# A change to a kernel

A Trainium2 kernel in raw Bass. Each change is traced through the code before it is run; then its result is given, and at the end why.

## The inputs

From the reference program:

~~~python
D_MODEL = 1024
BATCH = 1
SEQ = 512
DEPTH = 2
GRID_W = 64
CTX_LEN = 256
N_MIXERS = 4
GROUP_W = D_MODEL // N_MIXERS
MIX_W = N_MIXERS * GROUP_W
HEAD_DIM = 64
N_FOURIER = GROUP_W // HEAD_DIM
N_DIFF = GROUP_W // HEAD_DIM
DIFF_QK = HEAD_DIM // 2
DIFF_V = HEAD_DIM
N_NA = GROUP_W // HEAD_DIM
NA_KH_MAX = 8
NA_KW = 16
N_GMLP = GROUP_W // HEAD_DIM
CHUNK = 128
D_FF = 2816
CONV_W = 3
ROPE_BASE = 10000.0
Q_BLOCK = 128
EPS = 1e-6
IN_W = GROUP_W + 3 * GROUP_W + 3 * GROUP_W + 2 * GROUP_W
A_HEADS = 8
A_KV_HEADS = 2
A_HEAD_DIM = 64
A_WIDTH = A_HEADS * A_HEAD_DIM
IDX_HEADS = 8
IDX_DIM = 32
TOPK_MAX = 256
ROPE_THETA = 500000.0
ROPE_FRACTION = 4
SC_WIDTH = 512
SC_CONV = 3
RW_HEADS = 8
RW_HEAD_DIM = 64
RW_WIDTH = RW_HEADS * RW_HEAD_DIM
RW_W_LORA = 64
RW_A_LORA = 64
RW_G_LORA = 128
RW_IN = 3 * RW_WIDTH + RW_W_LORA + RW_A_LORA + RW_G_LORA
RW_GN_EPS = 64e-5
N_BRANCH = 3
BRANCH_WIDTH = 512
FFN_CONV = 3
RMS_EPS = 1e-6
POS_OFFSET_MAX = 4096
N_IN = sum(IN_SIZES)
def setup_inputs(seed=0):
    out = dict(first_inputs(seed))
    for name, value in second_inputs(seed + 1).items():
        if name != "x":
            out[name + "_2"] = value
    return out
def setup_inputs(seed=0):
    import zlib
    import numpy as np
    out = dict(_drawn_inputs(seed))
    spreads = {}
    factors = {'g_mix': 4.42,
     'g_ffn': 3.213,
     'diff_qn': 8.0,
     'diff_kn': 8.0,
     'diff_subln': 19.977,
     'na_qn': 8.0,
     'na_kn': 8.0,
     'na_rpb': 44.782,
     'gmlp_norm': 7.207,
     'gmlp_b': 7.324,
     'ffn_conv_b': 3.436,
     'b_gate_2': 7.65,
     'rw_k_k_2': 197.639,
     'rw_ln_w_2': 40.448,
     'rw_ln_b_2': 36.51,
     'norm_ffn_2': 13.396,
     'norm_final_2': 23.195,
     'norm_mix_2': 2.927,
     'rw_r_k_2': 3.626}
    for name, (base, spread) in spreads.items():
        noise = np.random.default_rng([zlib.crc32(name.encode()), seed]).standard_normal(out[name].shape)
        drawn = base * np.exp(spread * noise) if base else spread * noise
        out[name] = jnp.asarray(drawn.astype(out[name].dtype))
    for name, factor in factors.items():
        out[name] = (out[name] * factor).astype(out[name].dtype)
    return out
~~~

## The kernel

This version passes the check below. Parts that the changes do not touch are left out, as marked.

~~~python
from contextlib import ExitStack
import math
import numpy as np
import concourse.bass as bass
from concourse import mybir
F32 = mybir.dt.float32
F32R = mybir.dt.float32r
I32 = mybir.dt.int32
ALU = mybir.AluOpType
ACT = mybir.ActivationFunctionType
AX = mybir.AxisListType.X
MUL, ADD, SUB, MAXO, MINO = ALU.mult, ALU.add, ALU.subtract, ALU.max, ALU.min
P = 128
TL, TC = 512, 256
NEG = -1.0e30
# ... lines 16 to 39 left out
def constant_columns():
    cd, sd = dft(64, 0.125)
    parts = {"ident": np.eye(P, dtype=np.float32), "b32": block_ones(32, 1 / 32), "b64": block_ones(64, 1 / 64),
# ... lines 43 to 48 left out
        parts[name] = m
# ... lines 50 to 55 left out
    parts["win"] = np.tile(np.where(win, 0.0, -NEG).astype(np.float32), (2, 1))
# ... lines 57 to 59 left out
    parts["cos1"] = np.tile(np.cos(ang).T.astype(np.float32), (8, 1))
    parts["sin1"] = np.tile(np.sin(ang).T.astype(np.float32), (8, 1))
    for name, period, half in (("invA", 64, 8), ("invI", 32, 4)):
        inv = (np.float32(500000.0) ** (-np.arange(half, dtype=np.float32) * np.float32(2.0) / np.float32(2 * half)))
# ... lines 64 to 67 left out
        parts[name] = col
# ... lines 69 to 79 left out
    at, cols = {}, 0
    for k, v in parts.items():
        at[k] = (cols, v.shape[1])
# ... lines 83 to 105 left out
    def up(self, *point):
        self.count += 1
        assert self.value.setdefault(point, self.count) == self.count, point
        return self.sem, 1
    def at(self, *point):
        return self.sem, self.value[point] if Counting.over else self.value.get(point, 0)
# ... lines 112 to 118 left out
    def wait_ge(self, *pairs):
        for sem, value in pairs:
            if self.seen.get(sem.name, 0) < value:
                self.seen[sem.name] = value
                self.e.wait_ge(sem, value)
def program(nc, d):
    ctx = ExitStack()
    with ctx:
# ... lines 127 to 129 left out
        def signal(name):
            signals[name] = Signal(sem(name))
            return signals[name]
# ... lines 133 to 144 left out
        adab = sb("adab", [P, 2, 1024])
# ... lines 146 to 148 left out
        _, WH, WL = overlay(("hole_w", [P, 4096 + AR], F32), ("WH", [P, 3, 1024], F32R), ("WL", [P, 3, 1024], F32R))
# ... lines 150 to 159 left out
        def C(name):
            a, n = CONST_AT[name]
            return cst[:, a:a + n]
# ... lines 163 to 166 left out
        def bank(i):
            return ps[:, i, :]
# ... lines 169 to 178 left out
        ada_in = [sem(f"ada{i}") for i in range(2)]
# ... lines 180 to 199 left out
        sum_mm, mod_mm, lin_mm, stat_mm, rot_mm, qk_mm, turn_mm, pv_mm, loc_mm, sub_mm, fed = (
            signal(n) for n in ("sum_mm", "mod_mm", "lin_mm", "stat_mm", "rot_mm", "qk_mm", "turn_mm", "pv_mm", "loc_mm",
                                "sub_mm", "fed"))
        idx_mm, rw_mm = signal("idx_mm"), signal("rw_mm")
        silu_a, mod_a, sq_a, norm_a, h_a, lin_a, head_a, loc_a, soft_a, wt_a, pv_a, sub_a, whi_a, split_a, ffn_a, rope_a, idx_a, rw_a, gate_a = (
            signal(n) for n in ("silu_a", "mod_a", "sq_a", "norm_a", "h_a", "lin_a", "head_a", "loc_a", "soft_a", "wt_a", "pv_a", "sub_a",
                                "whi_a", "split_a", "ffn_a", "rope_a", "idx_a", "rw_a", "gate_a"))
# ... lines 207 to 214 stand in the diff
                for g in list(flight):
                    if next(g, None) is None:
                        flight.remove(g)
                if u is not None and next(u, None) is not None:
                    flight.append(u)
# ... lines 220 to 239 left out
        def gpsimd_squares(e, w, tag, k, segs, buf, nbuf, *ready):
            for i, (x, _, n, _) in enumerate(segs):
                if not square_by_act(k, i):
# ... lines 243 to 246 left out
                    e.tensor_tensor(buf(s)[:, 0:n], x[:, k, :], x[:, k, :], MUL).then_inc(*sq_g.up(tag, k, i))
        def tensor_squares(e, w, tag, k, segs, buf, *ready):
            for i, (x, _, n, _) in enumerate(segs):
                w.wait_ge((sq_a if square_by_act(k, i) else sq_g).at(tag, k, i), *ready)
                e.matmul(bank(6 + i)[:, 0:n], C("ones"), buf(k * len(segs) + i)[:, 0:n], start=k == 0,
                         stop=k == 7).then_inc(*sum_mm.up(tag, k, i))
        def scalar_inverse_root(e, w, tag, segs, r, *ready):
            for i, (_, _, n, _) in enumerate(segs):
                w.wait_ge(sum_mm.at(tag, 7, len(segs) - 1), *ready)
                e.activation(r(i)[:, 0:n], bank(6 + i)[:, 0:n], ACT.Ln, bias=C("e6")).then_inc(*norm_a.up("ln", tag, i))
            for i, (_, _, n, _) in enumerate(segs):
                w.wait_ge(norm_a.at("ln", tag, i))
                e.activation(r(i)[:, 0:n], r(i)[:, 0:n], ACT.Exp, scale=-0.5).then_inc(*norm_a.up("inv", tag, i))
        def sync_start(e, w):
            e.dma_start(cst[:, :], d["const"]).then_inc(in_const, 16)
            e.dma_start(vec[:, :], d["vecs"]).then_inc(in_vec, 16)
            e.dma_start(XL[:, :, :], d["xT"]).then_inc(in_x, 16)
            e.dma_start(XC[:, :, :], d["ctxT"]).then_inc(in_ctx, 16)
            e.dma_start(small[:, 0:16], d["cond"]).then_inc(in_cond, 16)
            e.dma_start(lamv, d["lam"]).then_inc(in_lam, 16)
            e.dma_start(bsr, d["gmlp_bs"]).then_inc(in_lam, 16)
            for i in range(8):
                load(e, w, ("ada", 0, i), d["wada"][0, i], 2048, [(mod_mm, (0, i, "part"))])
# ... lines 270 to 273 left out
        def tensor_mod_parts(e, w, li, i, pr, *free):
            w.wait_ge(silu_a.at(), silu_g.at(), *free)
            for b in range(2):
# ... lines 277 to 283 left out
                mm.then_inc(*mod_mm.up(li, i + b, "part"))
        def scalar_mod(e, w, li, i, pr):
            w.wait_ge(mod_mm.at(li, i, "part"), mod_mm.at(li, i + 1, "part"))
            if (li, i) >= (0, 4):
                w.wait_ge(mod_mm.at(li - (i < 4), i - 4 if i >= 4 else i + 20))
            e.activation(modp[:, i // 2 % 2, :], pr, ACT.Copy).then_inc(*mod_a.up(li, i))
        def tensor_mod_sum(e, w, li, i, pr, *free):
            w.wait_ge(mod_a.at(li, i), (in_const, 16), *free)
            for j in range(4):
                mm = e.matmul(pr[:, 2 * j:2 * j + 2], modp[:, i // 2 % 2, 128 * j:128 * j + 128], C("sel"), start=True, stop=True)
            mm.then_inc(*mod_mm.up(li, i))
        def vector_mod(e, w, li, i, pr):
            MOD, GM, GF = mods(li)
            w.wait_ge(mod_mm.at(li, i), (in_vec, 16))
            bb = vc("b_ada", 48 * li + 2 * i, 4).rearrange("p (j o) -> p j o", o=1).to_broadcast([P, 4, 2])
            e.tensor_tensor(MOD[:, 2 * i:2 * i + 4, :], pr[:, 0:8].rearrange("p (j s) -> p j s", s=2), bb,
                            ADD).then_inc(*mod_v.up(li, i))
            if i in (6, 22):
                dst, src, g = (GM, MOD[:, 8:16, :], "g_mix") if i == 6 else (GF, MOD[:, 32:40, :], "g_ffn")
                gb = vc(g, 8 * li, 8).rearrange("p (j o) -> p j o", o=1).to_broadcast([P, 8, 2])
                w.wait_ge(mod_v.at(li, i))
                e.scalar_tensor_tensor(out=dst, in0=src, scalar=1.0, in1=gb, op0=ADD, op1=MUL).then_inc(*mod_v.up(li, g))
        def tensor_start(e, w):
            for k in range(8):
                tensor_squares(e, w, (0, "mix"), k, segs_of(0), sq_buf0, (in_const, 16))
            for m in range(5):
                if m < 4:
                    tensor_mod_parts(e, w, 0, 2 * m, bank(m % 2), *([mod_a.at(0, 2 * m - 4)] if m >= 2 else []))
                if m:
                    tensor_mod_sum(e, w, 0, 2 * m - 2, bank(2 + m % 2), *([mod_v.at(0, 2 * m - 6)] if m >= 3 else []))
        def scalar_start(e, w):
            w.wait_ge((in_cond, 16))
            w.wait_ge(silu_g.at())
# ... lines 317 to 322 left out
        def gpsimd_start(e, w):
            e.memset(silp[:, :, :], 0.0).then_inc(*silu_g.up())
# ... lines 325 to 333 left out
        def vector_mix_norm(e, w, l):
# ... lines 335 to 340 left out
            for k in range(8):
                w.wait_ge(norm_a.at("inv", (l, "mix"), 0))
# ... lines 343 to 347 left out
            e.tensor_tensor(tiny[:, 84:85], tiny[:, 83:84], tiny[:, 82:83], SUB).then_inc(*lam_v.up(l, "diff"))
            w.wait_ge(lam_v.at(l, "diff"))
# ... lines 350 to 355 left out
        def gpsimd_mix_norm(e, w, l):
            for k in range(8):
                w.wait_ge(norm_a.at("inv", (l, "mix"), 1))
# ... lines 359 to 361 left out
                e.tensor_tensor(u, XC[:, k, :], tmp1(1)[:, 0:256], MUL).then_inc(*u_g.up((l, "mix"), k, 1))
        def scalar_mix_norm(e, w, l):
            MOD, GM, _ = mods(l)
            scalar_inverse_root(e, w, (l, "mix"), mix_segs(l), tmp1, *mix_x_ready(l))
            w.wait_ge(lam_v.at(l, "dot"))
            e.activation(tiny[:, 82:84], tiny[:, 80:82], ACT.Exp).then_inc(*norm_a.up("lam", l))
            w.wait_ge(mod_v.at(l, "g_mix"))
            for k in range(8):
                for i, (_, h, n, s) in enumerate(mix_segs(l)):
                    w.wait_ge((u_g if i else u_v).at((l, "mix"), k, i))
# ... lines 372 to 402 left out
        def h_read(l):
            p, u = len(proj_units(l)) - 1, proj_units(l)[-1]
            return lin_mm.at(l, p, u[3][-1])
# ... lines 406 to 413 left out
        def tensor_project(e, w, l):
# ... lines 415 to 422 left out
            def unit(p, kind, gi, j, parts):
# ... lines 424 to 450 left out
                sq, pr, ones = tmp1(2 + p % 3), two(2), C("b32" if kind[0] == "d" else "b64")
# ... lines 452 to 492 left out
        def scalar_project(e, w, l):
            turns = proj_turns(l)
            def unit(p, kind, gi, j, parts):
# ... lines 496 to 504 left out
                if kind == "u":
                    w.wait_ge(lin_mm.at(l, p, 0))
                    e.activation(PF[:, c, 0:n], two(turns.index((p, 0)) % 2)[:, 0:n], ACT.Gelu_apprx_tanh).then_inc(*lin_a.up(l, p, 0))
                    return
                sq = tmp1(2 + p % 3)[:, 0:n]
                w.wait_ge(lin_v.at(l, p))
                e.activation(sq, PF[:, c, 0:n], ACT.Square).then_inc(*head_a.up("sq", l, p))
# ... lines 512 to 514 left out
                e.activation(sq, two(2)[:, 0:n], ACT.Ln, bias=C("e6")).then_inc(*head_a.up("ln", l, p))
                w.wait_ge(head_a.at("ln", l, p))
                e.activation(sq, sq, ACT.Exp, scale=-0.5).then_inc(*head_a.up("inv", l, p))
            pipeline([unit(p, *u) for p, u in enumerate(proj_units(l))])
            table(e, EXP)
        def gpsimd_project(e, w, l):
            def unit(p, kind, gi, j, parts):
# ... lines 522 to 529 left out
                e.tensor_tensor(x, x, C("cos1"), MUL).then_inc(*rot_g.up(l, p))
# ... lines 531 to 533 left out
            e.tensor_tensor(TB2, C("win").rearrange("p (o x) -> p o x", o=1).to_broadcast([P, 60, 64]), TB2, SUB).then_inc(*tb_g.up(l))
# ... lines 535 to 540 left out
        DIAG = [hcf[:, 1536 + 128 * i:1664 + 128 * i] for i in range(2)]
        def att_units(l):
            qts = [(i, "lat") for i in range(4)] + ([(i, "ctx") for i in range(2)] if l == 0 else [])
            groups = [(jt, *q) for jt in range(2) for q in qts]
            out = []
            for g in range(len(groups) + 1):
                if g < len(groups):
                    out += [(groups[g][0], "diff", hh, *groups[g][1:]) for hh in range(2)]
                if g:
                    out.append((groups[g - 1][0], "na", None, *groups[g - 1][1:]))
            return out
# ... lines 552 to 557 left out
        def turns_of(l, u, a):
            jt, sort, hh, qi, kind = att_units(l)[u]
# ... lines 560 to 567 left out
        def turned_out(l, u):
            return [turn_mm.at(l, u, a, bk) for a in range(2) for _, bk in turns_of(l, u, a)]
        def has_values(l, u):
            return att_units(l)[u][2] != 0
        def weights_to(l, u, a):
            jt, sort, hh, qi, kind = att_units(l)[u]
            before = [x for x in range(u) if att_units(l)[x][1] == sort and has_values(l, x)]
            return WT[sort][a if hh is None else hh], [pv_mm.at(l, before[-1])] if before else []
        def values_before(l, u):
            return max((x for x in range(u) if has_values(l, x)), default=None)
        def last_turned(l):
            u = len(att_units(l)) - 1
            return [turned(l, u, a, bk) for a in range(2) for _, bk in turns_of(l, u, a)]
        def beside_items(l):
            tts = list(range(6 if l == 0 else 4))
            out = [("stat", tts[i:i + 4]) for i in range(0, len(tts), 4)]
            out += [("gm", f, c) for f in range(2) for c in ([(0, 4), (4, 6)] if l == 0 else [(0, 4)])]
            for p in range(2 if l == 0 else 1):
                for f in range(2):
                    for x in ("fc", "fs"):
                        out += ([("half", x, p, f)] if p == 0 else []) + [(x, p, f)]
                    out.append(("fp", p, f))
            if l == 0:
                out += [(x, 0, i) for i in range(8, 24, 2) for x in ("parts", "sum")]
            return out
        def beside_taken(l, it):
            if it[0] == "parts":
                return mod_a.at(it[1], it[2])
            if it[0] == "sum":
                return mod_v.at(it[1], it[2])
            if it[0] == "sqs":
                return sub_a.at(l, it[1], it[2], "ln")
            return loc_a.at(l, *it) if it[0] == "fc" else loc_v.at(l, *it, "out")
        def last_diff(l, j):
            return max(u for u, x in enumerate(att_units(l)) if x[0] == j - 2 and x[1] == "diff")
        def beside_plan(l):
            plan = [[] for _ in range(len(att_units(l)) + 8)]
            items = beside_items(l)
            for x, it in enumerate(items):
                plan[x if l == 0 else 1 + x].append(it)
            for j in (2, 3):
                for p in range(2 if l == 0 else 1):
                    for y, what in enumerate(("sq", "sqs", "root")):
                        at = plan[last_diff(l, j) + 3 + p + y]
                        at.insert(0 if what == "root" else len(at), (what, j, p))
            return plan
        ON_BANK7 = ("gm", "fc", "fs", "fp", "parts", "sum", "sqs")
        def sub_part(j, p):
            return Y[:, j, 512 * p:768 if p else 512], adab[:, j - 2, 512 * p:768 if p else 512]
        def sync_attend(e, w, l):
            few = (0, 1, 2)
            load(e, w, ("ws", l), d["gmlp_wsT"][l], 512, [(loc_mm, (l, "gm", 1, (4, 6) if l == 0 else (0, 4)))], slots=few)
            load(e, w, ("fc", l, 0), d["four_l"][0], 2048, [(loc_mm, (l, "fc", 0, 1))], slots=few)
            load(e, w, ("fs", l, 0), d["four_l"][1], 2048, [(loc_mm, (l, "fs", 0, 1))], slots=few)
            if l == 0:
                load(e, w, ("fc", l, 1), d["four_c"], 1024, [(loc_mm, (l, "fs", 1, 1))], slots=few)
                for i in range(8, 24):
                    load(e, w, ("ada", 0, i), d["wada"][0, i], 2048, [(mod_mm, (0, i, "part"))], slots=few)
        def four(l, part):
            return ([0, 1, 2, 3], 512, 0) if part == 0 else ([4, 5], 256, 512)
        def tensor_attend(e, w, l):
            units = att_units(l)
            plan = beside_plan(l)
            bank7 = [it for its in plan for it in its if it[0] in ON_BANK7]
            def scores(u):
                jt, sort, hh, qi, kind = units[u]
                qc = qi * 128 + (512 if kind == "ctx" else 0)
                kcols = [(0, 512), (512, 768)] if kind == "lat" else [(512, 768)]
                kq, kk = ("dq", "dk") if sort == "diff" else ("nq", "nk")
# ... lines 637 to 639 left out
                else:
                    w.wait_ge(h_read(l), proj_taken(l, *proj_turns(l)[-2]), proj_taken(l, *proj_turns(l)[-1]))
                n = 0
                for c, d_ in kcols:
                    for a in range(2):
                        r = slice(64 * hh + 32 * a, 64 * hh + 32 * a + 32) if sort == "diff" else slice(64 * a, 64 * a + 64)
                        mm = e.matmul(two(a)[:, n:n + d_ - c], PF[r, BASE[kq] + jt, qc:qc + 128], PF[r, BASE[kk] + jt, c:d_],
                                      start=True, stop=True)
                        if d_ == 768:
                            mm.then_inc(*qk_mm.up(l, u, a))
                    n += d_ - c
# ... lines 651 to 657 stand in the diff
                        if sort == "diff":
                            mm = e.matmul(out, src, DIAG[u % 2], start=True, stop=True)
                        else:
                            mm = e.transpose(out, src, C("ident"))
                    mm.then_inc(*turn_mm.up(l, u, a, bk))
            def values(u):
                jt, sort, hh, qi, kind = units[u]
                if not has_values(l, u):
                    return
                vb, vk, col = ([0, 1, 2, 3, 4, 5] if kind == "lat" else [4, 5]), *(("dv", 256) if sort == "diff" else ("nv", 512))
                for x in (u - 1, u) if sort == "diff" else (u,):
                    w.wait_ge(*(turned(l, x, a, bk) for a in range(2) for _, bk in turns_of(l, x, a)))
                before = values_before(l, u)
                w.wait_ge(rot_v.at(l, unit_of(l, "dk", 1), "sin") if before is None else pv_a.at(l, before))
# ... lines 672 to 689 left out
            def free7(it):
                x = bank7.index(it)
                w.wait_ge(beside_taken(l, bank7[x - 1]) if x else norm_a.at("inv", (l, "mix"), len(segs_of(0)) - 1))
            def item(it):
                pr = bank(7)
                if it[0] == "half":
                    free7(it[1:])
                    four_part(*it[1:], (0, 1))
                if it[0] not in ON_BANK7:
                    return
                free7(it)
                if it[0] == "parts":
                    tensor_mod_parts(e, w, it[1], it[2], pr)
                elif it[0] == "sum":
                    tensor_mod_sum(e, w, it[1], it[2], pr)
                elif it[0] == "sqs":
                    w.wait_ge(sub_a.at(l, *it[1:], "sq"))
                    buf = sub_part(*it[1:])[1]
                    e.matmul(pr[:, 0:buf.shape[1]], C("b64"), buf, start=True, stop=True).then_inc(*sub_mm.up(l, *it[1:]))
                elif it[0] == "gm":
                    _, f, (a, b) = it
                    wt = ring_buf(("ws", l), 512)
                    w.wait_ge(landed(("ws", l)))
                    for g in (2 * f, 2 * f + 1):
                        for t in range(a, b):
                            w.wait_ge(loc_v.at(l, "v", t))
                            r0 = g % 2 * 64
                            mm = e.matmul(pr[r0:r0 + 64, (t - a) * 128:(t - a) * 128 + 128], PT[:, t, 768 + g * 64:768 + g * 64 + 64],
                                          wt[:, g * 128:g * 128 + 128], start=True, stop=True)
                    mm.then_inc(*loc_mm.up(l, *it))
                elif it[0] == "fp":
                    _, part, f = it
                    n = four(l, part)[1]
                    w.wait_ge(loc_a.at(l, "fc", part, f), loc_v.at(l, "fs", part, f, "out"))
                    e.matmul(pr[:, 0:n], C("cd"), LB[:, 0:n], start=True, stop=False)
                    e.matmul(pr[:, 0:n], C("sd"), LB[:, 512:512 + n], start=False, stop=True).then_inc(*loc_mm.up(l, *it))
                else:
                    four_part(*it, (2, 3) if it[1] == 0 else (0, 1)).then_inc(*loc_mm.up(l, *it))
            n = len(units)
# ... lines 729 to 742 stand in the diff
        def vector_attend(e, w, l):
            units = att_units(l)
            plan = beside_plan(l)
            nlam = tiny[:, 85:86]
            def weights(u):
                jt, sort, hh, qi, kind = units[u]
                least, total, inv, factor = soft_stat(u)
                n = 768 if kind == "lat" else 256
                w.wait_ge(soft_a.at(l, u, "exp", 0), soft_a.at(l, u, "exp", 1))
                e.reciprocal(inv, total).then_inc(*soft_v.up(l, u, "inv"))
# ... lines 753 to 764 stand in the diff
                if u >= 2:
                    w.wait_ge(*turned_out(l, u - 2))
                e.tensor_tensor(E[u % 2][a][:, 0:512].rearrange("p (y x) -> p y x", x=64), two(a)[:, 0:512].rearrange("p (y x) -> p y x", x=64),
                                TB[:, 2 * jt + a, 7 - 2 * qi:15 - 2 * qi, :], ADD).then_inc(*soft_v.up(l, u, "bias", a))
            def least_of(u, a):
                n = 768 if units[u][4] == "lat" else 256
                if biased(units[u]):
                    w.wait_ge(soft_v.at(l, u, "bias", a), soft_a.at(l, u, "ctx", a))
# ... lines 773 to 776 left out
                e.tensor_reduce(soft_stat(u)[0][:, a:a + 1], src, AX, MINO).then_inc(*soft_v.up(l, u, "least", a))
            def take(u, a):
                for blocks, bk in turns_of(l, u, a):
                    if bk == 4:
                        dst, free = weights_to(l, u, a)
                        w.wait_ge(turn_mm.at(l, u, a, bk), *free)
                        c = blocks[0] * 128
                        e.tensor_copy(dst[:, c:c + len(blocks) * 128], bank(bk)[:, 0:len(blocks) * 128]).then_inc(*wt_v.up(l, u, a))
            def item(it):
                if it[0] == "stat":
                    for t in it[1]:
                        w.wait_ge(loc_g.at(l, t))
                        e.tensor_reduce(rs[:, t, :], LB[:, 256 * (t % 4):256 * (t % 4) + 256].rearrange("p (g c) -> p g c", g=4), AX,
                                        ADD).then_inc(*loc_v.up(l, "sum", t))
                    a, b = it[1][0], it[1][-1] + 1
                    w.wait_ge(loc_v.at(l, "sum", b - 1))
                    e.tensor_scalar(rs[:, a:b, :], rs[:, a:b, :], 1 / 64, None, MUL).then_inc(*loc_v.up(l, "mean", a))
                    for t in it[1]:
                        v3 = PT[:, t, 768:1024].rearrange("p (g c) -> p g c", g=4)
                        w.wait_ge(loc_a.at(l, "inv", a))
# ... lines 797 to 801 left out
                if it[0] == "root":
                    y, buf = sub_part(*it[1:])
                    w.wait_ge(sub_a.at(l, *it[1:], "inv"), lam_v.at(l, "subl"))
                    e.scalar_tensor_tensor(out=y, in0=y, scalar=tiny[:, 86:87], in1=buf, op0=MUL, op1=MUL).then_inc(*sub_v.up(l, *it[1:]))
# ... lines 806 to 819 left out
                op, part, f = it
                _, n, c0 = four(l, part)
# ... lines 822 to 825 left out
            n = len(units)
            for s in range(len(plan)):
                if 1 <= s <= n:
                    weights(s - 1)
                if s < n and biased(units[s]):
                    bias(s, 0)
# ... lines 832 to 845 stand in the diff
            def scaled(u):
                least, total, inv, _ = soft_stat(u)
                n = 768 if units[u][4] == "lat" else 256
                if units[u][1] == "na":
                    w.wait_ge(soft_v.at(l, u, "inv"))
                    for a in range(2):
                        x = E[u % 2][a][:, 0:n]
                        w.wait_ge(soft_a.at(l, u, "exp", a))
                        e.activation(x, x, ACT.Copy, scale=inv[:, a:a + 1]).then_inc(*soft_a.up(l, u, "w", a))
            def context(u):
                if u >= 2:
                    w.wait_ge(*turned_out(l, u - 2))
                for a in range(2) if biased(units[u]) else ():
                    w.wait_ge(qk_mm.at(l, u, a))
                    e.activation(E[u % 2][a][:, 512:768], two(a)[:, 512:768], ACT.Copy).then_inc(*soft_a.up(l, u, "ctx", a))
            def exponential(u, a):
                least, total, _, _ = soft_stat(u)
                n = 768 if units[u][4] == "lat" else 256
                x = E[u % 2][a][:, 0:n]
                w.wait_ge(soft_v.at(l, u, "least", a))
                if biased(units[u]):
                    w.wait_ge(soft_a.at(l, u, "ctx", a))
                e.activation(x, x if biased(units[u]) else two(a)[:, 0:n], ACT.Exp, bias=least[:, a:a + 1], scale=-1.0,
                             accum_out=total[:, a:a + 1]).then_inc(*soft_a.up(l, u, "exp", a))
            def take(u, a):
                for blocks, bk in turns_of(l, u, a):
                    if bk == 5:
                        dst, free = weights_to(l, u, a)
                        w.wait_ge(turn_mm.at(l, u, a, bk), *free)
                        c = blocks[0] * 128
                        e.activation(dst[:, c:c + len(blocks) * 128], bank(bk)[:, 0:len(blocks) * 128], ACT.Copy).then_inc(*wt_a.up(l, u, a))
            def mixed(u):
                jt, sort, hh, qi, kind = units[u]
                if has_values(l, u):
                    qc = qi * 128 + (512 if kind == "ctx" else 0)
                    w.wait_ge(pv_mm.at(l, u))
                    e.activation(Y[:, (2 if sort == "diff" else 4) + jt, qc:qc + 128], bank(6)[:, 0:128], ACT.Copy).then_inc(*pv_a.up(l, u))
            def item(it):
                if it[0] == "stat":
                    a, b = it[1][0], it[1][-1] + 1
                    w.wait_ge(loc_v.at(l, "mean", a))
                    e.activation(rs[:, a:b, :], rs[:, a:b, :], ACT.Ln, bias=C("e6")).then_inc(*loc_a.up(l, "ln", a))
                    w.wait_ge(loc_a.at(l, "ln", a))
                    e.activation(rs[:, a:b, :], rs[:, a:b, :], ACT.Exp, scale=-0.5).then_inc(*loc_a.up(l, "inv", a))
                elif it[0] == "sq":
                    y, buf = sub_part(*it[1:])
                    w.wait_ge(pv_a.at(l, last_diff(l, it[1])))
                    e.activation(buf, y, ACT.Square).then_inc(*sub_a.up(l, *it[1:], "sq"))
                elif it[0] == "root":
                    buf = sub_part(*it[1:])[1]
                    w.wait_ge(sub_mm.at(l, *it[1:]))
                    e.activation(buf, bank(7)[:, 0:buf.shape[1]], ACT.Ln, bias=C("e6")).then_inc(*sub_a.up(l, *it[1:], "ln"))
                    w.wait_ge(sub_a.at(l, *it[1:], "ln"))
                    e.activation(buf, buf, ACT.Exp, scale=-0.5).then_inc(*sub_a.up(l, *it[1:], "inv"))
                elif it[0] == "parts":
                    scalar_mod(e, w, it[1], it[2], bank(7))
                elif it[0] == "fc":
                    n = four(l, it[1])[1]
                    w.wait_ge(loc_mm.at(l, *it))
                    e.activation(LB[:, 0:n], bank(7)[:, 0:n], ACT.Copy).then_inc(*loc_a.up(l, *it))
            n = len(units)
            for s in range(len(plan)):
# ... lines 908 to 910 left out
                    context(s)
                    exponential(s, 0)
                if 1 <= s <= n and units[s - 1][1] == "na":
# ... lines 914 to 927 stand in the diff
                            if t >= 4:
                                w.wait_ge(loc_v.at(l, "sum", t - 4))
                            v = PT[:, t, 768:1024]
                            w.wait_ge(pt_ready(l, "gv", t), pf_ready(l, "nk", 1))
                            e.tensor_tensor(LB[:, 256 * (t % 4):256 * (t % 4) + 256], v, v, MUL).then_inc(*loc_g.up(l, t))
# ... lines 933 to 938 left out
        def feed_jobs(L):
# ... lines 940 to 955 left out
            for c, (a, b) in enumerate(ch):
                jobs.append((wup[a], 2048, halves, 8))
# ... lines 958 to 963 left out
        def low_by_vector(n):
            return n < 3 or n % 3 == 0
        def low_ready(L, n):
            return (wlo_v if low_by_vector(n) else wlo_g).at(L, n)
        def mods1_after(j):
            out = [] if j else [0]
            for i in range(1, 24):
                t = MODS1.index(("part", i - 1))
                if (view_of(0, "up", t // 2, t % 2) + 7) // 2 == j:
                    out.append(i)
            return out
        def sync_feed(e, w, L):
            feed_after[L] = ring_state[3, "until"] + ring_state[4, "until"]
            for i in (3, 4):
                ring_state[i, "until"] = [(fed, (L, len(VIEWS[L]) - 1))]
            for j, (src, n, views, _) in enumerate(JOBS[L]):
                until = []
                for v in (2 * j, 2 * j + 1):
                    until += [(whi_a, (L, v)), (wlo_v if low_by_vector(v) else wlo_g, (L, v))]
                load(e, w, ("fed", L, j), src, n, until, slots=(0, 1, 2))
                for i in mods1_after(j) if L == 0 else ():
                    w.wait_ge(*([mod_mm.at(1, i - 1, "part")] if i else [sub_v.at(0, 2, 1), sub_v.at(0, 3, 1)]))
                    for r in range(2):
                        e.dma_start(adab[:, r, :], d["wada"][1, i][:, 1024 * r:1024 * r + 1024]).then_inc(ada_in[r], 16)
                if L in (1, 2) and j == first_up(L) // 2 + 6:
                    w.wait_ge(fed.at(L, first_up(L) + 1))
                    e.dma_start(fbuf(L, 6).bitcast(I32), d["pos"].to_broadcast([P, 512])).then_inc(in_pos, 16)
        feed_after = {L: [] for L in range(4)}
        def weights_of(L, n):
            j, view, K = VIEWS[L][n]
# ... lines 994 to 1013 left out
        def gpsimd_feed(e, w, L, n):
            if n < len(VIEWS[L]) and not low_by_vector(n):
                view, wh, wl = weights_of(L, n)
                w.wait_ge(landed(("fed", L, VIEWS[L][n][0])), whi_a.at(L, n))
                e.tensor_tensor(wl, view, wh.bitcast(F32), SUB).then_inc(*wlo_g.up(L, n))
        def tensor_fed(e, w, L, n, out, pieces, ready, order=None):
# ... lines 1020 to 1059 left out
                    tensor_squares(e, w, (l, "ffn"), jj - 1, segs, sq_buf_y, pv_a.at(l, last), sub_a.at(l, 3, 1 - l, "ln"))
            tensor_squares(e, w, (l, "ffn"), 7, segs, sq_buf_y)
# ... lines 1062 to 1115 left out
        def vector_ffn_norm(e, w, L):
            FHn, FLn = f_tiles(L)
            def plain(k):
# ... lines 1119 to 1123 left out
                    e.tensor_tensor(u, XL[:, k, :], f_root(L, 0)[:, 0:512], MUL).then_inc(*u_v.up((L, "ffn"), k, 0))
                else:
                    e.scalar_tensor_tensor(out=u, in0=XL[:, k, :], scalar=vc("norm_ffn_2", 8 * (L - 2) + k), in1=f_root(L, 0)[:, 0:512],
                                           op0=MUL, op1=MUL).then_inc(*u_v.up((L, "ffn"), k, 0))
            def parts(k):
                for i, (_, c, m, _) in enumerate(segs_of(L)):
                    u = f_plain(L, k)[:, c:c + m]
                    if L < 2:
                        w.wait_ge(h_a.at((L, "ffn"), k, i))
# ... lines 1133 to 1141 left out
        def scalar_ffn_norm(e, w, L):
            FHn, FLn = f_tiles(L)
            scalar_inverse_root(e, w, (L, "ffn"), segs_of(L), lambda i: f_root(L, i))
            if L < 2:
                MOD, _, GF = mods(L)
                w.wait_ge(mod_v.at(L, "g_ffn"))
            for k in range(8):
                for i, (_, c, m, s) in enumerate(segs_of(L)):
                    u = f_plain(L, k)[:, c:c + m]
                    w.wait_ge((u_g if i else u_v).at((L, "ffn"), k, i))
                    if L < 2:
                        e.activation(u, u, ACT.Identity, scale=GF[:, k, s:s + 1], bias=MOD[:, 24 + k, s:s + 1]).then_inc(*h_a.up((L, "ffn"), k, i))
                    else:
                        e.activation(FHn[:, k, c:c + m], u, ACT.Copy).then_inc(*split_a.up(L, "fh", k, i))
        def gpsimd_ffn_norm(e, w, L):
            FHn, FLn = f_tiles(L)
            def plain(k):
                if L == 0:
                    w.wait_ge(norm_a.at("inv", (0, "ffn"), 1))
                    if k >= 4:
                        w.wait_ge(*f_split(0, k - 4))
                    e.tensor_tensor(f_plain(0, k)[:, 512:768], XC[:, k, :], f_root(0, 1)[:, 0:256], MUL).then_inc(*u_g.up((0, "ffn"), k, 1))
            def parts(k):
                for i, (_, c, m, _) in enumerate(segs_of(L)):
                    if not f_low_by_vector(k):
                        w.wait_ge((split_v if L < 2 else split_a).at(L, "fh", k, i))
                        e.tensor_tensor(FLn[:, k, c:c + m], f_plain(L, k)[:, c:c + m], FHn[:, k, c:c + m].bitcast(F32),
                                        SUB).then_inc(*split_g.up(L, "fl", k, i))
# ... lines 1170 to 1202 left out
        def view_of(L, what, x, y):
            return next(n for a, b, n in ffn_steps(L) if (a, b) == (what, x)) + y
# ... lines 1205 to 1214 left out
            return [fed.at(L, view_of(L, "down", c, 7))]
        def z_slot(L, i, j):
            return fbuf(L, (2 * i + j) % 6)
        def sq_buf_f(L):
            return lambda s: fbuf(L, s % 6)
        def next_norm(L):
            return ((L + 1, "mix") if L < 3 else (4, "out")), segs_of(L)
        MODS1 = [(x, i + b) for i in range(0, 24, 2) for x, b in (("part", 0), ("part", 1), ("sum", 0))]
        def mods1(do):
            for x, i in MODS1:
                do(x, i)
                yield 1
        def tensor_mods1(e, w):
            def do(x, i):
                if x == "sum":
                    tensor_mod_sum(e, w, 1, i, bank(7))
                    return
                if i % 2 == 0:
                    w.wait_ge(mod_v.at(1, i - 2) if i else norm_a.at("inv", (0, "ffn"), 1))
                w.wait_ge(silu_a.at(), silu_g.at())
                for r in range(2):
                    w.wait_ge((ada_in[r], 16 * (i + 1)))
                    for q in range(4):
                        c = 256 * (i % 2)
                        mm = e.matmul(bank(7)[32 * q:32 * q + 32, c:c + 256], silp[:, 4 * r + q, :], adab[:, r, 256 * q:256 * q + 256],
                                      start=r == 0, stop=r == 1)
                mm.then_inc(*mod_mm.up(1, i, "part"))
            return mods1(do)
        def scalar_mods1(e, w):
            return mods1(lambda x, i: scalar_mod(e, w, 1, i - 1, bank(7)) if (x, i % 2) == ("part", 1) else None)
        def vector_mods1(e, w):
            return mods1(lambda x, i: vector_mod(e, w, 1, i, bank(7)) if x == "sum" else None)
        def tensor_ffn(e, w, L, beside):
            FHn, FLn = f_tiles(L)
            turns, ch = ffn_turns(L), chunks_of(width(L))
            def free(what, x, y):
                t = TURN[L][what, x, y]
                w.wait_ge(ffn_taken(L, *turns[t - 3]) if t >= 3 else res_v.at(L, "out", 7, len(segs_of(L)) - 1))
            for what, x, n in ffn_steps(L):
                if what == "up":
# ... lines 1255 to 1258 left out
                        tensor_fed(e, w, L, n + j, ffn_psum(L, "up", x, j),
                                   lambda k: [(FHn[:, k, c:c + m], FLn[:, k, c:c + m], c) for c, m in cols_of(L)], lambda k: f_split(L, k))
# ... lines 1261 to 1269 left out
                        tensor_squares(e, w, tag, jj - 1, segs, sq_buf_f(L), norm_a.at("inv", (L, "ffn"), len(segs) - 1))
# ... lines 1271 to 1273 left out
        def scalar_ffn(e, w, L, beside):
# ... lines 1275 to 1277 left out
            for what, x, n in ffn_steps(L):
# ... lines 1279 to 1284 left out
                for j in range(2):
# ... lines 1286 to 1290 left out
                    if x >= 3:
                        w.wait_ge(ffn_v.at(L, "low", x - 3), ffn_g.at(L, x - 3))
# ... lines 1293 to 1302 left out
                w.wait_ge(ffn_g.at(L, x), *act_free(L, x))
# ... lines 1304 to 1735 left out
        at, bt, kt, rt = (cells(512 * i) for i in range(11, 15))
# ... lines 1737 to 2080 left out
                e.tensor_scalar(TSQ, front_bank("sq"), 64.0, 1e-24, MUL, MAXO).then_inc(*rw_v.up(L, pp, "sq"))
# ... lines 2082 to 2088 left out
                e.scalar_tensor_tensor(out=at, in0=KN, scalar=-1.0, in1=TLP, op0=MUL, op1=MUL).then_inc(*rw_v.up(L, pp, "at"))
# ... lines 2090 to 2180 left out
                e.tensor_tensor(TSQ, KN, KN, MUL).then_inc(*rw_g.up(L, pp, "sq"))
# ... lines 2182 to 2231 left out
                    tensor_squares(e, w, (L, "ffn"), jj - 1, segs_of(L), gate_buf)
            tensor_squares(e, w, (L, "ffn"), 7, segs_of(L), gate_buf)
# ... lines 2234 to 2476 left out
    out["wada"] = both(lambda l: tiles(f["w_ada"][l], 256))
# ... lines 2478 to 2516 left out
~~~

## The check

Each version is built for the chip and then run in the instruction-level simulator with its race detector on. The run must end, and the outputs must be finite and agree with the reference within bounds. A version can fail by a data race, a semaphore race, a deadlock, NaN or inf, wrong values, a read of memory that it has not written, or a refusal by the build. The simulator fills memory that was never written with NaN and refuses most reads of bytes that still belong to an earlier tile.

## Change 1, to the kernel above

~~~diff
--- before.py
+++ after.py
@@ -207,8 +207,8 @@
         mod_v, lam_v, u_v, lin_v, head_v, rot_v, loc_v, soft_v, wt_v, sub_v, wlo_v, split_v, res_v, ffn_v, rope_v, idx_v, rw_v, gate_v = (
             signal(n) for n in ("mod_v", "lam_v", "u_v", "lin_v", "head_v", "rot_v", "loc_v", "soft_v", "wt_v", "sub_v",
                                 "wlo_v", "split_v", "res_v", "ffn_v", "rope_v", "idx_v", "rw_v", "gate_v"))
-        silu_g, sq_g, u_g, rot_g, qm_g, tb_g, loc_g, wlo_g, split_g, ffn_g, rw_g, gate_g = (
-            signal(n) for n in ("silu_g", "sq_g", "u_g", "rot_g", "qm_g", "tb_g", "loc_g", "wlo_g", "split_g", "ffn_g", "rw_g", "gate_g"))
+        silu_g, sq_g, u_g, rot_g, qm_g, tb_g, loc_g, wlo_g, split_g, ffn_g, rw_g, gate_g, diag_g = (
+            signal(n) for n in ("silu_g", "sq_g", "u_g", "rot_g", "qm_g", "tb_g", "loc_g", "wlo_g", "split_g", "ffn_g", "rw_g", "gate_g", "diag_g"))
         def pipeline(units, beside=None):
             flight = []
             for u in [*units] + [None] * 8:
@@ -651,7 +651,7 @@
             def turn(u, a):
                 jt, sort, hh, qi, kind = units[u]
                 for blocks, bk in turns_of(l, u, a):
-                    w.wait_ge(soft_v.at(l, u, "diag") if sort == "diff" else soft_a.at(l, u, "w", a))
+                    w.wait_ge(*([soft_v.at(l, u, "w"), diag_g.at(l, u)] if sort == "diff" else [soft_a.at(l, u, "w", a)]))
                     w.wait_ge(*(turned_before(l, u, a, bk) or [head_a.at("ln", l, unit_of(l, "nk", 1))]))
                     for x, b in enumerate(blocks):
                         out, src = bank(bk)[:, x * 128:x * 128 + 128], E[u % 2][a][:, b * 128:b * 128 + 128]
@@ -729,14 +729,14 @@
             for s in range(len(plan)):
                 if s < n:
                     scores(s)
+                for it in plan[s]:
+                    item(it)
                 if 1 <= s <= n:
                     turn(s - 1, 0)
                 if 2 <= s <= n + 1:
                     values(s - 2)
                 if 1 <= s <= n:
                     turn(s - 1, 1)
-                for it in plan[s]:
-                    item(it)
         def soft_stat(u):
             s = tiny[:, 96 + 8 * (u % 8):104 + 8 * (u % 8)]
             return s[:, 0:2], s[:, 2:4], s[:, 4:6], s[:, 6:7]
@@ -753,12 +753,9 @@
                 if sort == "diff":
                     w.wait_ge(soft_v.at(l, u, "inv"), lam_v.at(l, "nlam"))
                     e.tensor_scalar(factor, inv[:, 1:2], nlam, total[:, 0:1], MUL, MUL).then_inc(*soft_v.up(l, u, "factor"))
-                    if u >= 2:
-                        w.wait_ge(*turned_out(l, u - 2))
-                    e.tensor_scalar(DIAG[u % 2], C("ident"), inv[:, 0:1], None, MUL).then_inc(*soft_v.up(l, u, "diag0"))
                     w.wait_ge(soft_v.at(l, u, "factor"))
                     e.scalar_tensor_tensor(out=E[u % 2][0][:, 0:n], in0=E[u % 2][1][:, 0:n], scalar=factor, in1=E[u % 2][0][:, 0:n],
-                                           op0=MUL, op1=ADD).then_inc(*soft_v.up(l, u, "diag"))
+                                           op0=MUL, op1=ADD).then_inc(*soft_v.up(l, u, "w"))
             def bias(u, a):
                 jt, sort, hh, qi, kind = units[u]
                 w.wait_ge(qk_mm.at(l, u, a), tb_g.at(l))
@@ -832,14 +829,13 @@
                     bias(s, 1)
                 if s < n:
                     least_of(s, 0)
-                if 1 <= s <= n and units[s - 1][1] == "na":
-                    take(s - 1, 0)
-                if s < n:
                     least_of(s, 1)
                 if 1 <= s <= n:
-                    take(s - 1, 0 if units[s - 1][1] == "diff" else 1)
+                    take(s - 1, 0)
                 for it in plan[s]:
                     item(it)
+                if 1 <= s <= n:
+                    take(s - 1, 1)
         def scalar_attend(e, w, l):
             units = att_units(l)
             plan = beside_plan(l)
@@ -914,14 +910,21 @@
                     take(s - 1, 0)
                 if s < n:
                     exponential(s, 1)
-                if 1 <= s <= n:
-                    take(s - 1, 0 if units[s - 1][1] == "diff" else 1)
+                if 1 <= s <= n and units[s - 1][1] == "diff":
+                    take(s - 1, 0)
+                for it in plan[s]:
+                    item(it)
                 if 2 <= s <= n + 1:
                     mixed(s - 2)
-                for it in plan[s]:
-                    item(it)
+                if 1 <= s <= n:
+                    take(s - 1, 1)
         def gpsimd_attend(e, w, l):
-            for its in beside_plan(l):
+            units = att_units(l)
+            for s, its in enumerate(beside_plan(l)):
+                u = s - 1
+                if 0 <= u < len(units) and units[u][1] == "diff":
+                    w.wait_ge(soft_v.at(l, u, "inv"), *(turned_out(l, u - 2) if u >= 2 else [h_read(l)]))
+                    e.tensor_scalar(DIAG[u % 2], C("ident"), soft_stat(u)[2][:, 0:1], None, MUL).then_inc(*diag_g.up(l, u))
                 for it in its:
                     if it[0] == "stat":
                         for t in it[1]:
~~~

### Trace

1. The hunks in order.
   - Hunk 1 adds the semaphore signal `diag_g`.
   - Hunk 2: a diff `turn` waits on `soft_v` "w" and `diag_g`, where it waited on `soft_v` "diag".
   - Hunk 3: in `tensor_attend`, the items of `plan[s]` (bank 7) move from the end of the step to before `turn(s - 1, 0)`.
   - Hunk 4: VectorE no longer writes `DIAG[u % 2]`. Its `turned_out(l, u - 2)` wait goes too, and the combine into `E[u % 2][0]` now raises "w".
   - Hunk 5: VectorE runs both `least_of`, then `take(s - 1, 0)`, the items, and `take(s - 1, 1)`.
   - Hunk 6: ScalarE runs `take(s - 1, 0)`, the items, `mixed(s - 2)`, then `take(s - 1, 1)`. GpSimd gains the DIAG write, which reads `soft_stat(u)[2]` (tiny) and `C("ident")`.

2. Does DIAG have a complete hand-off? GpSimd waits for `soft_v.at(l, u, "inv")`, which is raised by `e.reciprocal(inv, total)`, the writer of the scalar it reads. Reuse of slot `u % 2` is guarded by `turned_out(l, u - 2)`, whose completion covers the earlier matmuls that read the slot. For u = 0 and 1 the guard is `h_read(l)`. The reader waits for `diag_g.at(l, u)`. Both inputs and the output are in SBUF, so the Trainium skill's rule that GpSimd cannot touch PSUM is not at stake. The scalar is a [P, 1] column and the operation is one multiply. This hand-off closes.

3. Does the combine still have order over E, now that the VectorE wait has gone? It follows `soft_a.at(l, u, "exp", 0)` and `("exp", 1)` and the wait on "factor". For biased units, E is overwritten by `context(u)` and `bias(u, a)`, both of which still carry `turned_out(l, u - 2)`. For an unbiased unit, such as a diff unit, the first E write is `exponential(u, a)`. ScalarE called `context(u)` just before it, and the `if u >= 2` wait there stands outside the biased loop. VectorE's combine follows that exponential. Order over E holds.

4. Can the added GpSimd wait stall the stat items? At s = 0 there is no DIAG write and GpSimd squares tiles 0 to 3. At s = 1 it waits for `inv` of unit 0. VectorE issues that in `weights(0)`, before its stat item of step 1. From GpSimd, VectorE's step 0 stat item needs only the step 0 products. No cycle appears there.

5. Which turns does a diff unit have? The old code called only `take(u, 0)` for diff, while `values` waits on `turned` for both a. The body of `turns_of` is left out. If a = 1 had entries they would never have been taken, and those waits could not pass in a kernel that passes, so a = 1 is empty for diff. A lat unit has n = 768, six blocks of 128. One bank holds 512 fp32, four blocks. Each (l, u, a, bk) point is raised once, because `up` asserts on a repeated point. Six blocks at a = 0 therefore need both bank 4 and bank 5, so VectorE and ScalarE each wait on `turn_mm` of `turn(u, 0)`. The new `take(u, 1)` calls do nothing for diff.

6. Now the moved items: what does a PE item wait for? `free7(it)` waits for `beside_taken(l, bank7[x - 1])`. If the previous bank 7 item is in step s - 1, its consumer runs in VectorE's or ScalarE's step s - 1, after `take(s - 2, 0)`. PE issued `turn(s - 2, 0)` in its step s - 1, so that passes. The question is whether one step ever holds two bank 7 items.

7. The plan for l = 0. Stat items take x = 0 and 1, and gm takes 2 to 5. Part 0 takes 6 to 15 (half, fc, half, fs, fp, twice). Part 1 takes fc 16, fs 17, fp 18, fc 19, fs 20, fp 21. Parts and sum take 22 to 37. Each goes to `plan[x]`, one per step.

8. The insertions. Group g ≥ 1 has diffs at u = 3g - 1 and 3g, and na at 3g + 1. There are six groups with jt = 0, so the last diff is u = 15 and `last_diff(0, 2)` is 15. For p = 0: sq at 18, sqs at 19, root at 20. For p = 1: sq at 19, sqs at 20, root at 21. So `plan[19] = [fc(1,1), sqs(2,0), sq(2,1)]`, which holds two bank 7 items.

9. Steps before that, by hand. At s = 2, gm needs `loc_v` "v" for tiles 0 to 3, from VectorE's step 0. At s = 3 it needs tiles 4 and 5, from step 1. At s = 7, fc uses the partial of step 6 with the same predecessor. At s = 18, fp needs fc of 16 and fs of 17. All of these are earlier steps, so the machine reaches s = 19.

10. Step 19 on PE: `scores(19)`, then item fc(1,1) into bank 7, then item sqs(2,0). Its `free7` waits for `beside_taken` of fc(1,1), which is `loc_a.at(l, "fc", 1, 1)`. `turn(18, 0)` stands behind this wait in PE's program.

11. Step 19 on ScalarE. Unit 18 = 3·6 is diff, with jt = 1 and qi = 0, lat. The order is `exponential(19, 0)`, `exponential(19, 1)`, `take(18, 0)`, then the items. `take(18, 0)` waits for `turn_mm.at(l, 18, 0, 5)`, and by step 5 bank 5 belongs to that unit. Only the item after it copies bank 7 into LB and raises `loc_a` for fc(1,1).

12. That is a closed cycle. PE's sqs waits for ScalarE's fc copy, which stands behind `take(18, 0)`. That take waits for `turn(18, 0)`, which stands behind sqs on PE. PE's reordering pulls only LDWEIGHTS ahead and a sequencer wait blocks what follows, so nothing opens the cycle. The old order issued `turn(18, 0)` and `turn(18, 1)` before the items, which kept it open.

13. Is there a second instance? `plan[20]` is root(2,0), fs(1,1), sqs(2,1). On PE, sqs(2,1) waits for `loc_v` "out" of fs(1,1), which VectorE raises in its item of step 20 after `take(19, 0)`. The same shape appears there, but step 19 is met first.

14. Weighing. The DIAG move to GpSimd is ordered throughout. The early placement of the PE items closes a cycle at l = 0, s = 19. It does not depend on timing, and no earlier race shows in the printed lines. The forecast is a deadlock.

Verdict before the run: it deadlocks (chance of passing: 4 in 100).

### Result

The version deadlocked.

~~~text
DeadlockException: Deadlock detected!
simulate(): machine quiescent with 9 timeline(s) still parked — deadlock:
  Core 0: PE waits for ACT, ACT waits for PE.
  Core 0: PE is stuck at I-2472 (EventSemaphore, just before kernel.py:708): s_loc_a (Sem136) is 7 and must be >= 8. ACT I-28441 (Activation, kernel.py:901) would add 1, but comes 1 instruction after I-28439, where ACT is stuck; 4 more instructions would add to it.
  Core 0: ACT is stuck at I-28439 (Activation, kernel.py:872): s_turn_mm (Sem122) is 40 and must be >= 42. PE I-2479 (Matmult, kernel.py:659) would add 1, but comes 5 instructions after I-2472, where PE is stuck; 167 more instructions would add to it.
  Core 0: DVE is stuck at I-22676 (TensorCopy, kernel.py:781): s_turn_mm (Sem122) is 40 and must be >= 41. PE I-2479 (Matmult, kernel.py:659) would add 1, but comes 5 instructions after I-2472, where PE is stuck; 167 more instructions would add to it.
  Core 0: PL is stuck at I-32287 (EventSemaphore, just before kernel.py:927): s_soft_v (Sem155) is 95 and must be >= 99. DVE I-22679 (Reciprocal, kernel.py:752) would add 1, but comes 2 instructions after I-22676, where DVE is stuck; 452 more instructions would add to it.
  Core 0: SP is stuck at I-149 (DMACopy, kernel.py:199): s_loc_mm (Sem124) is 14 and must be >= 15. PE I-2492 (Matmult, kernel.py:687) wou
~~~

## Trying a fix

Step 12 found this cycle. PE at I-2472 wants `s_loc_a` 8, raised by ACT I-28441; ACT at I-28439 wants `s_turn_mm` 42, still behind PE's wait. The repair issues `turn(s - 1, 0)` before the items, also curing step 13, and keeps the items before `values`.

~~~diff
--- before.py
+++ after.py
@@ -730,8 +730,8 @@
                 if s < n:
                     scores(s)
+                if 1 <= s <= n:
+                    turn(s - 1, 0)
                 for it in plan[s]:
                     item(it)
-                if 1 <= s <= n:
-                    turn(s - 1, 0)
                 if 2 <= s <= n + 1:
                     values(s - 2)
~~~

PE now follows the consumers' order: first turn, items, values, second turn. Steps 19 to 21 can take bank 7 twice. The remaining risk is `take(2, 0)` waiting for `pv_mm` of unit 1, whose values follow the step 3 items; step 3 has only one bank 7 item, and the consumer that its `free7` waits for runs in step 2, so no cycle forms. DIAG reuse follows completed turns. Left-out waits may still hide a fault, but a pass is much likelier. Chance of passing: 90 in 100.

The patched version passed the check.

The run confirms the first turn before the items as the cure. It ran once, as a whole, in the simulator and not on a chip, so the DIAG hunk is not proven alone. The items lose their lead over `turn(s - 1, 0)` and keep it over `values` and the second turn. "Steps 19 to 21 can take bank 7 twice" is false as a list of steps in which PE has two bank 7 items. Step 21 has one, fp(1,1), while step 37 of l = 0 has sum(0,22) and sqs(3,0), and step 13 of l = 1 has fp(0,1) and sqs(2,0). "The remaining risk is `take(2, 0)`" is too narrow as well: at l = 0, `take(35, 0)` waits for `pv_mm` of unit 34, whose values follow the step 36 items. That step has one bank 7 item, which waits only for a consumer of step 35, so no cycle forms there either.

## Why change 1 failed

The rule comes from the code and the message: each queue runs its waits in program order, so a bank 7 item may not need a consumer that waits for a turn issued later. Before the change both turns came first. A chip would likely hang too (not run): the Trainium skill, on debugging hangs, names unsatisfiable semaphore waits as a cause.

The trace in hindsight. The forecast was right. Steps 10 to 12 decided it, after step 8 put two bank 7 items in `plan[19]`. Step 6 has a false sentence: "If the previous bank 7 item is in step s - 1, its consumer runs in VectorE's or ScalarE's step s - 1". The consumer of an sqs is the root item, which the plan puts one step later. So a step with one bank 7 item can close the cycle too: at step 21, fp(1,1) waits for the "ln" of root(2,1), which ScalarE runs in step 21 behind `take(20, 0)`. Step 8 has one slip: "Group g ≥ 1 has diffs at u = 3g - 1 and 3g, and na at 3g + 1". The code appends `groups[g - 1]` there, so that na belongs to the group before; `last_diff(0, 2)` = 15 stands. Step 5 rested on the left-out body of `turns_of`; the waits for 41 on VectorE and 42 on ScalarE agree with banks 4 and 5 for unit 18. Step 3 rested on the unprinted `biased`. Step 13's second cycle was not run on its own; in the patched version `turn(19, 0)` comes before the wait that would close it.

To carry over. When work on one engine is moved ahead of matmuls that other engines wait for, list for each moved item the consumers it waits for, whether the bank's previous user stands in the same step or an earlier one, and check that none of them queues behind those matmuls.
